# A change to a kernel

A Trainium2 kernel in Tile. Each change is traced through the code before it is run; then its result is given, and at the end why.

## The inputs

From the reference program:

~~~python
D_MODEL = 1024
BATCH = 1
SEQ = 2048
DEPTH = 1
GRID_W = 64
CTX_LEN = 256
D_MIX = D_MODEL
D_ATTN = D_MIX // 2
D_POOL = D_MIX - D_ATTN
MLA_HEADS = 4
QK_NOPE_DIM = 128
QK_ROPE_DIM = 64
QK_HEAD_DIM = QK_NOPE_DIM + QK_ROPE_DIM
V_HEAD_DIM = D_ATTN // MLA_HEADS
Q_LORA_RANK = 256
KV_LORA_RANK = 128
ROPE_AXIS_DIM = QK_ROPE_DIM // 2
ROPE_BASE = 10000.0
POOL_WINDOWS = (2, 4, 8, 16)
POOL_GROUPS = len(POOL_WINDOWS)
POOL_GROUP_DIM = D_POOL // POOL_GROUPS
Q_BLOCK = 128
NORM_EPS = 1e-6
OFF_CQ = 0
OFF_CKV = OFF_CQ + Q_LORA_RANK
OFF_KR = OFF_CKV + KV_LORA_RANK
OFF_GA = OFF_KR + QK_ROPE_DIM
OFF_PIN = OFF_GA + D_ATTN
OFF_GP = OFF_PIN + D_POOL
D_IN_PROJ = OFF_GP + D_POOL
kernel_name = "hymba_mla_pool_adaln_prefix"
_drawn_inputs = setup_inputs
def setup_inputs(seed: int = 0) -> dict:
    key = jax.random.key(seed)
    ks = jax.random.split(key, 20)
    f32 = jnp.float32
    nrm = lambda k, shape, s: jax.random.normal(k, shape, f32) * s
    return {
        "x": nrm(ks[0], (BATCH, SEQ, D_MODEL), 1.0),
        "c": nrm(ks[1], (BATCH, D_MODEL), 1.0),
        "ctx": nrm(ks[2], (BATCH, CTX_LEN, D_MODEL), 1.0),
        "c_ctx": nrm(ks[3], (D_MODEL,), 1.0),
        "w_mod": nrm(ks[4], (DEPTH, D_MODEL, 3 * D_MODEL), 0.5 * D_MODEL ** -0.5),
        "b_mod": nrm(ks[5], (DEPTH, 3 * D_MODEL), 0.02),
        "norm_g": 1.0 + nrm(ks[6], (DEPTH, D_MODEL), 0.1),
        "w_in": nrm(ks[7], (DEPTH, D_MODEL, D_IN_PROJ), D_MODEL ** -0.5),
        "q_lora_g": 1.0 + nrm(ks[8], (DEPTH, Q_LORA_RANK), 0.1),
        "w_uq": nrm(ks[9], (DEPTH, Q_LORA_RANK, MLA_HEADS * QK_HEAD_DIM), Q_LORA_RANK ** -0.5),
        "kv_lora_g": 1.0 + nrm(ks[10], (DEPTH, KV_LORA_RANK), 0.1),
        "w_ukv": nrm(ks[11], (DEPTH, KV_LORA_RANK, MLA_HEADS * (QK_NOPE_DIM + V_HEAD_DIM)), KV_LORA_RANK ** -0.5),
        "q_norm_g": 1.0 + nrm(ks[12], (DEPTH, QK_HEAD_DIM), 0.1),
        "k_norm_g": 1.0 + nrm(ks[13], (DEPTH, QK_HEAD_DIM), 0.1),
        "w_pool": nrm(ks[14], (DEPTH, POOL_GROUPS, POOL_GROUP_DIM, POOL_GROUP_DIM), POOL_GROUP_DIM ** -0.5),
        "pool_scale": 1.0 + nrm(ks[15], (DEPTH, D_POOL), 0.1),
        "w_out": nrm(ks[16], (DEPTH, D_MIX, D_MODEL), D_MIX ** -0.5),
    }
def setup_inputs(seed=0):
    import zlib
    import numpy as np
    out = dict(_drawn_inputs(seed))
    spreads = {}
    factors = {'ctx': 8.0,
     'c_ctx': 8.0,
     'b_mod': 5.518,
     'norm_g': 2.944,
     'q_lora_g': 8.0,
     'w_uq': 4.885,
     'kv_lora_g': 8.0,
     'q_norm_g': 8.0,
     'k_norm_g': 8.0,
     'pool_scale': 4.402}
    for name, (base, spread) in spreads.items():
        noise = np.random.default_rng([zlib.crc32(name.encode()), seed]).standard_normal(out[name].shape)
        drawn = base * np.exp(spread * noise) if base else spread * noise
        out[name] = __import__('jax').numpy.asarray(drawn.astype(out[name].dtype))
    for name, factor in factors.items():
        out[name] = (out[name] * factor).astype(out[name].dtype)
    return out
~~~

## The kernel

This version passes the check below.

~~~python
from contextlib import ExitStack
import concourse.bass as bass
import concourse.tile as tile
from concourse import mybir
from concourse.masks import make_identity
from concourse._compat import with_exitstack
F32 = mybir.dt.float32
F32R = mybir.dt.float32r
AF = mybir.ActivationFunctionType
ALU = mybir.AluOpType
AX = mybir.AxisListType
S, L, D = 2048, 256, 1024
KT = D // 128
H = 4
DN, DR, DV = 128, 64, 128
DQK = DN + DR
QR = 256
NTOK = 448
HB = 256
NKEY = L + S
NJ = NKEY // 128
EPS = 1e-6
SCALE = DQK ** -0.5
KW, VW = 768, 1152
CHUNKS = ((0, 512), (512, 512), (1024, 512), (1536, 512), (2048, 256))
G_A, G_PIN, G_P = 448, 960, 1472
@with_exitstack
def tile_hybrid_block(ctx: ExitStack, tc: tile.TileContext, x, c, cx, c_ctx, w_mod, b_mod, norm_g,
                      w_in, q_lora_g, w_uq, kv_lora_g, w_ukv, q_norm_g, k_norm_g, w_pool,
                      pool_scale, w_out, rope_t, edge_t, out):
    nc = tc.nc
    x, cx, out = x[0], cx[0], out[0]
    w_mod, w_in, w_uq, w_ukv, w_pool, w_out = (w[0] for w in (w_mod, w_in, w_uq, w_ukv, w_pool, w_out))
    b_mod, norm_g, q_lora_g, kv_lora_g = b_mod[0], norm_g[0], q_lora_g[0], kv_lora_g[0]
    q_norm_g, k_norm_g, pool_scale, c = q_norm_g[0], k_norm_g[0], pool_scale[0], c[0]
    cst = ctx.enter_context(tc.tile_pool(name="cst", bufs=1))
    sb = ctx.enter_context(tc.tile_pool(name="sb", bufs=1))
    sm = ctx.enter_context(tc.tile_pool(name="sm", bufs=3))
    ps = ctx.enter_context(tc.tile_pool(name="ps", bufs=1, space=bass.MemoryType.PSUM))
    dr = ctx.enter_context(tc.tile_pool(name="dr", bufs=1, space=bass.MemoryType.DRAM))
    BUFS = {"W": 5, "B": 8, "M": 6, "T": 10, "U": 5}
    PBUFS = {"A": 5, "X": 2, "O": 1}
    uid = [0]
    def nm(s):
        uid[0] += 1
        return f"{s}{uid[0]}"
    def st(tag, shape, dt=F32):
        return sb.tile([128] + list(shape), dt, tag=tag, bufs=BUFS[tag], name=nm(tag))
    def pt(tag, cols=512):
        return ps.tile([128, cols], F32, tag=tag, bufs=PBUFS[tag], name=nm("p" + tag))
    def small(n, tag):
        return sm.tile([128, n], F32, tag=tag, name=nm(tag))
    def split(src, hi, lo):
        nc.scalar.activation(out=hi, in_=src, func=AF.Copy)
        nc.vector.tensor_tensor(out=lo, in0=src, in1=hi.bitcast(F32), op=ALU.subtract)
    def rsqrt_mean(ssq, n, k, tag):
        t = small(k, tag + "m")
        nc.vector.tensor_scalar(out=t, in0=ssq, scalar1=1.0 / n, scalar2=EPS, op0=ALU.mult, op1=ALU.add)
        r = small(k, tag + "r")
        nc.gpsimd.tensor_tensor(out=r, in0=t, in1=nhalf[:, :k], op=ALU.pow)
        return r
    kd = dr.tile([H, 3, 128, 3, KW], F32, name="kd")
    vd = dr.tile([H, 2, 128, 2, VW], F32, name="vd")
    qd = dr.tile([H, 128, S], F32, name="qd")
    qrd = dr.tile([2, 128, S], F32, name="qrd")
    gad = dr.tile([H, 128, S], F32, name="gad")
    brd = dr.tile([2, H, 128, S], F32, name="brd")
    gated = dr.tile([D], F32, name="gated")
    rvd = dr.tile([16, 512], F32, name="rvd")
    ident = cst.tile([128, 128], F32, name="ident")
    make_identity(nc, ident)
    nhalf = cst.tile([128, 8], F32, name="nhalf")
    nc.vector.memset(nhalf, -0.5)
    junk = cst.tile([128, D], mybir.dt.bfloat16, name="junk")
    ones = cst.tile([128, 1], F32, name="ones")
    nc.vector.memset(ones, 1.0)
    def to_cols(vecs, name):
        rows = st("T", [128])
        n = 0
        for v in vecs:
            k = v.shape[0] // 128
            nc.sync.dma_start(out=rows[n:n + k, :], in_=v.rearrange("(a b) -> a b", b=128))
            n += k
        p = pt("X")
        nc.tensor.transpose(p[:, :n], rows[0:n, :], ident[0:n, 0:n])
        col = cst.tile([128, n], F32, name=name)
        nc.vector.tensor_copy(out=col, in_=p[:, :n])
        return col
    ccol = to_cols((c, c_ctx), "ccol")
    sc = cst.tile([128, 16], F32, name="sc")
    nc.scalar.activation(out=sc, in_=ccol, func=AF.Silu)
    half_src = {"c": (cx, 0)}
    for i in range(8):
        half_src[i] = (x, i * HB)
    xt = {}
    def load_x(hf):
        src, t0 = half_src[hf]
        t = st("B", [2, D])
        xt[hf] = t
        for k in range(2):
            nc.sync.dma_start(out=t[:, k], in_=src[t0 + k * 128:t0 + (k + 1) * 128, :])
            ssq = small(1, "xs")
            nc.scalar.activation(out=junk, in_=t[:, k], func=AF.Square, accum_out=ssq)
            r = rsqrt_mean(ssq, D, 1, "x")
            nc.vector.tensor_scalar(out=t[:, k], in0=t[:, k], scalar1=r, scalar2=None, op0=ALU.mult)
    scv = sc.rearrange("p (s k) -> p k s", k=KT)
    mcols = []
    for part in (1, 0):
        mp = [pt("A") for _ in range(2)]
        for k2 in range(KT // 2):
            wr = st("B", [2, D])
            nc.sync.dma_start(out=wr, in_=w_mod[k2 * 256:(k2 + 1) * 256, part * D:(part + 1) * D].rearrange("(k p) n -> p k n", p=128))
            for kk in range(2):
                k = 2 * k2 + kk
                for n in range(2):
                    nc.tensor.matmul(mp[n][0:2, :], lhsT=scv[:, k, :], rhs=wr[:, kk, n * 512:(n + 1) * 512],
                                     start=(k == 0), stop=(k == KT - 1))
        if part:
            load_x(0)
        mrow = st("M", [D])
        nc.scalar.copy(out=mrow[0:2, 0:512], in_=mp[0][0:2, :])
        nc.vector.tensor_copy(out=mrow[0:2, 512:1024], in_=mp[1][0:2, :])
        mc = pt("X")
        mcv = mc[:, 0:16].rearrange("p (k s) -> p k s", s=2)
        for k in range(KT):
            nc.tensor.transpose(mcv[:, k, :], mrow[0:2, k * 128:(k + 1) * 128], ident[0:2, 0:2])
        if part:
            col = to_cols((norm_g, b_mod, q_lora_g, kv_lora_g, q_norm_g[0:128], k_norm_g[0:128], pool_scale), "col")
            normc, bmc = col[:, 0:8], col[:, 8:32]
            qlc, kvlc, psc = col[:, 32:34], col[:, 34:35], col[:, 37:41]
        modc = cst.tile([128, KT, 2], F32, name=f"modc{part}")
        nc.vector.tensor_tensor(out=modc, in0=mcv, in1=bmc[:, part * 8:part * 8 + 8].unsqueeze(2).broadcast_to([128, KT, 2]),
                                op=ALU.add)
        mcols.append(modc)
    ac, shc = cst.tile([128, KT, 2], F32, name="ac"), mcols[1]
    nc.vector.scalar_tensor_tensor(out=ac, in0=mcols[0], scalar=1.0, in1=normc.unsqueeze(2).broadcast_to([128, KT, 2]),
                                   op0=ALU.add, op1=ALU.mult)
    FORDER = [(f, g) for g in range(H) for f in (G_PIN, G_P, G_A)]
    wq = []
    def load_w(n):
        f, g = FORDER[n % 12]
        raw = st("M", [KT, 128])
        nc.sync.dma_start(out=raw, in_=w_in[:, f + g * 128:f + (g + 1) * 128].rearrange("(k p) n -> p k n", p=128))
        w = st("B", [2, KT, 128], F32R)
        split(raw, w[:, 0], w[:, 1])
        wq.append(w)
    load_w(0)
    load_x(1)
    wth = [st("B", [2304], F32R) for _ in range(2)]
    wtl = st("W", [4608], F32R)
    wtok = [[w[:, 0:1792].rearrange("p (k n) -> p k n", k=4) for w in wth],
            [wtl[:, i * 1792:(i + 1) * 1792].rearrange("p (k n) -> p k n", k=4) for i in range(2)]]
    ukv = [[w[:, 1792:2304] for w in wth], [wtl[:, 3584 + i * 512:4096 + i * 512] for i in range(2)]]
    for kk in range(4):
        raw = st("M", [2, NTOK])
        nc.sync.dma_start(out=raw, in_=w_in[kk * 256:(kk + 1) * 256, 0:NTOK].rearrange("(k p) n -> p k n", p=128))
        k0 = kk % 2 * 2
        split(raw, wtok[0][kk // 2][:, k0:k0 + 2, :], wtok[1][kk // 2][:, k0:k0 + 2, :])
    uw_ = st("W", [4608], F32R)
    uq = [uw_[:, i * 1536:(i + 1) * 1536].rearrange("p (k n) -> p k n", k=2) for i in range(2)]
    wp_ = st("M", [2, H, 128], F32R)
    wph, wpl = wp_[:, 0], wp_[:, 1]
    raw = st("M", [H, 128])
    nc.sync.dma_start(out=raw, in_=w_pool.rearrange("g c d -> c g d"))
    split(raw, wph, wpl)
    raw = st("M", [H * 256])
    nc.sync.dma_start(out=raw, in_=w_ukv)
    nc.vector.tensor_scalar(out=raw, in0=raw, scalar1=kvlc, scalar2=None, op0=ALU.mult)
    for i in range(2):
        split(raw[:, i * 512:(i + 1) * 512], ukv[0][i], ukv[1][i])
    for k in range(2):
        raw = st("M", [H * DQK])
        nc.sync.dma_start(out=raw, in_=w_uq[k * 128:(k + 1) * 128, :])
        nc.vector.tensor_scalar(out=raw, in0=raw, scalar1=qlc[:, k:k + 1], scalar2=None, op0=ALU.mult)
        split(raw, uq[0][:, k, :], uq[1][:, k, :])
    gqk = cst.tile([128, 1], F32, name="gqk")
    nc.vector.tensor_tensor(out=gqk, in0=col[:, 35:36], in1=col[:, 36:37], op=ALU.mult)
    edge = cst.tile([128, 4, 16], F32, name="edge")
    nc.sync.dma_start(out=edge, in_=edge_t.partition_broadcast(128))
    gr = cst.tile([128, 2, 2, DR], F32, name="gr")
    for i, g in ((0, q_norm_g), (1, k_norm_g)):
        nc.sync.dma_start(out=gr[:, i, 0], in_=g[DN:].partition_broadcast(128))
        a, b = (gr[:, i, j].rearrange("p (a b c) -> p a b c", a=2, b=2) for j in range(2))
        for j in range(2):
            nc.vector.tensor_copy(out=b[:, :, j], in_=a[:, :, 1 - j])
    kg = gr[:, 1, 0]
    hT = {}
    def prod(hf):
        if hf not in xt:
            load_x(hf)
        t = xt.pop(hf)
        si = 1 if hf == "c" else 0
        hw = st("W", [2, KT, HB], F32R)
        hi, lo = hw[:, 0], hw[:, 1]
        hT[hf] = (hi, lo)
        for k2 in range(KT // 2):
            p = pt("X")
            pv = p.rearrange("p (k n) -> p k n", k=2)
            for kk in range(2):
                for k in range(2):
                    kt = k2 * 2 + kk
                    nc.tensor.transpose(pv[:, kk, k * 128:(k + 1) * 128], t[:, k, kt * 128:(kt + 1) * 128], ident)
            h = st("T", [2, HB])
            for kk in range(2):
                kt = k2 * 2 + kk
                nc.vector.tensor_scalar(out=h[:, kk, :], in0=pv[:, kk, :], scalar1=ac[:, kt, si:si + 1],
                                        scalar2=shc[:, kt, si:si + 1], op0=ALU.mult, op1=ALU.add)
            split(h, hi[:, k2 * 2:k2 * 2 + 2, :], lo[:, k2 * 2:k2 * 2 + 2, :])
            yield
    def tok(hf, k):
        hi, lo = hT[hf]
        is_c = hf == "c"
        c0 = QR if is_c else 0
        if not is_c:
            cs = st("U", [2, DR])
            nc.sync.dma_start(out=cs, in_=rope_t[hf * 2 + k])
            tab = st("U", [4, DR])
            nc.gpsimd.tensor_tensor(out=tab.rearrange("p (a b) d -> p a b d", a=2), in0=gr,
                                    in1=cs.unsqueeze(1).broadcast_to([128, 2, 2, DR]), op=ALU.mult)
        if True:
            j = k if is_c else 2 + hf * 2 + k
            t0 = 0 if is_c else hf * HB + k * 128
            ksl = slice(k * 128, (k + 1) * 128)
            p = pt("A")
            n = 0
            for kt in range(KT):
                wh, wl = (w[kt // 4][:, kt % 4, c0:NTOK] for w in wtok)
                for a, b in ((hi, wh), (hi, wl), (lo, wh)):
                    nc.tensor.matmul(p[:, c0:NTOK], lhsT=a[:, kt, ksl], rhs=b, start=(n == 0), stop=(n == 23))
                    n += 1
            u = st("T", [NTOK])
            nc.scalar.copy(out=u[:, c0:NTOK], in_=p[:, c0:NTOK])
            ssq = small(3, "us")
            for i, (a, b) in enumerate(((0, 256), (256, 384), (384, 448))):
                if i or not is_c:
                    nc.scalar.activation(out=junk[:, a:b], in_=u[:, a:b], func=AF.Square, accum_out=ssq[:, i:i + 1])
            rkv = rsqrt_mean(ssq[:, 1:2], 128, 1, "kv")
            nc.vector.tensor_scalar(out=u[:, 256:384], in0=u[:, 256:384], scalar1=rkv, scalar2=None, op0=ALU.mult)
            kr = sm.tile([128, DR], F32, tag="krp", bufs=2, name=nm("kr"))
            if is_c:
                nc.gpsimd.tensor_tensor(out=kr, in0=u[:, 384:448], in1=kg, op=ALU.mult)
            else:
                rq = rsqrt_mean(ssq[:, 0:1], QR, 1, "cq")
                nc.vector.tensor_scalar(out=u[:, 0:256], in0=u[:, 0:256], scalar1=rq, scalar2=None, op0=ALU.mult)
                kr2 = sm.tile([128, DR], F32, tag="krq", bufs=2, name=nm("kr2"))
                nc.gpsimd.tensor_tensor(out=kr, in0=u[:, 384:448], in1=tab[:, 2, :], op=ALU.mult)
                uv = u[:, 384:448].rearrange("p (a b c) -> p a b c", a=2, b=2)
                sv = tab[:, 3, :].rearrange("p (a b c) -> p a b c", a=2, b=2)
                kv2 = kr2.rearrange("p (a b c) -> p a b c", a=2, b=2)
                for b in range(2):
                    nc.gpsimd.tensor_tensor(out=kv2[:, :, b, :], in0=uv[:, :, 1 - b, :], in1=sv[:, :, b, :], op=ALU.mult)
                nc.gpsimd.tensor_tensor(out=kr, in0=kr, in1=kr2, op=ALU.add)
            yield
            first = 2 if is_c else 0
            tp = pt("X")
            for i in range(first, 3):
                nc.tensor.transpose(tp[:, i * 128:(i + 1) * 128], u[:, i * 128:(i + 1) * 128], ident)
            lh, ll = st("T", [3, 128], F32R), st("T", [3, 128], F32R)
            tv = tp[:, 0:384].rearrange("p (i n) -> p i n", i=3)
            split(tv[:, first:], lh[:, first:], ll[:, first:])
            yield
            kvp = [pt("A") for _ in range(2)]
            for b in range(2):
                for n, (a, w) in enumerate(((lh, 0), (lh, 1), (ll, 0))):
                    nc.tensor.matmul(kvp[b], lhsT=a[:, 2, :], rhs=ukv[w][b],
                                     start=(n == 0), stop=(n == 2))
            sk = small(H, "sk")
            vh, vl = st("T", [H, 128], F32R), st("T", [H, 128], F32R)
            kn = st("T", [H, 128])
            krs = st("U", [H, DR])
            for b in range(2):
                v4 = kvp[b].rearrange("p (h n) -> p h n", h=2)
                for i in range(2):
                    nc.scalar.activation(out=junk[:, 0:128], in_=v4[:, i, 0:128], func=AF.Square,
                                         accum_out=sk[:, 2 * b + i:2 * b + i + 1])
                split(v4[:, :, 128:256], vh[:, 2 * b:2 * b + 2, :], vl[:, 2 * b:2 * b + 2, :])
            nc.vector.tensor_scalar(out=sk, in0=sk, scalar1=ssq[:, 2:3], scalar2=None, op0=ALU.add)
            rk = rsqrt_mean(sk, DQK, H, "k")
            for b in range(2):
                v4 = kvp[b].rearrange("p (h n) -> p h n", h=2)
                nc.vector.tensor_tensor(out=kn[:, 2 * b:2 * b + 2, :], in0=v4[:, :, 0:128],
                                        in1=rk[:, 2 * b:2 * b + 2].unsqueeze(2).broadcast_to([128, 2, 128]),
                                        op=ALU.mult)
            nc.vector.tensor_tensor(out=krs, in0=kr.unsqueeze(1).broadcast_to([128, H, DR]),
                                    in1=rk.unsqueeze(2).broadcast_to([128, H, DR]), op=ALU.mult)
            kt_, ksl2 = j // 6, slice((j % 6) * 128, (j % 6 + 1) * 128)
            vt_, vsl = j // 9, slice((j % 9) * 128, (j % 9 + 1) * 128)
            nc.sync.dma_start(out=vd[:, vt_, :, 0, vsl].rearrange("h p n -> p h n"), in_=vh.bitcast(F32))
            nc.sync.dma_start(out=vd[:, vt_, :, 1, vsl].rearrange("h p n -> p h n"), in_=vl.bitcast(F32))
            if not is_c:
                qs = st("M", [H, DQK])
                qsf = qs.rearrange("p h n -> p (h n)")
                sqq = small(H, "sq")
                for b in range(2):
                    qp = pt("A")
                    n = 0
                    for i in range(2):
                        for a, w in ((lh, 0), (lh, 1), (ll, 0)):
                            nc.tensor.matmul(qp[:, 0:384], lhsT=a[:, i, :], rhs=uq[w][:, i, b * 384:(b + 1) * 384],
                                             start=(n == 0), stop=(n == 5))
                            n += 1
                    nc.scalar.copy(out=qsf[:, b * 384:(b + 1) * 384], in_=qp[:, 0:384])
                for h in range(H):
                    nc.scalar.activation(out=junk[:, 0:DQK], in_=qs[:, h, :], func=AF.Square, accum_out=sqq[:, h:h + 1])
                rq = rsqrt_mean(sqq, DQK, H, "q")
                nc.vector.tensor_tensor(out=qs, in0=qs, in1=rq.unsqueeze(2).broadcast_to([128, H, DQK]), op=ALU.mult)
                m1 = st("U", [H, DR])
                m2 = st("U", [H, DR])
                nc.gpsimd.tensor_tensor(out=m1, in0=qs[:, :, DN:], in1=tab[:, 0:1, :].broadcast_to([128, H, DR]),
                                        op=ALU.mult)
                for a in range(2):
                    for b in range(2):
                        o = a * 32 + b * 16
                        s = DN + a * 32 + (1 - b) * 16
                        nc.gpsimd.tensor_tensor(out=m2[:, :, o:o + 16], in0=qs[:, :, s:s + 16],
                                                in1=tab[:, 1:2, o:o + 16].broadcast_to([128, H, 16]), op=ALU.mult)
                nc.gpsimd.tensor_tensor(out=m1, in0=m1, in1=m2, op=ALU.add)
            yield
            tp = pt("X")
            for h in range(H):
                nc.tensor.transpose(tp[:, h * 128:(h + 1) * 128], kn[:, h, :], ident)
            kh, kl = st("T", [H, 128], F32R), st("T", [H, 128], F32R)
            khf, tpf = kh.rearrange("p h n -> p (h n)"), kl.rearrange("p h n -> p (h n)")
            nc.scalar.activation(out=khf, in_=tp, func=AF.Identity, scale=gqk)
            nc.vector.scalar_tensor_tensor(out=tpf, in0=tp, scalar=gqk, in1=khf.bitcast(F32),
                                           op0=ALU.mult, op1=ALU.subtract)
            nc.sync.dma_start(out=kd[:, kt_, :, 0, ksl2].rearrange("h p n -> p h n"), in_=kh.bitcast(F32))
            nc.sync.dma_start(out=kd[:, kt_, :, 1, ksl2].rearrange("h p n -> p h n"), in_=kl.bitcast(F32))
            tp = pt("X")
            for i in range(2):
                nc.tensor.transpose(tp[:, i * 128:(i + 1) * 128],
                                    krs[:, 2 * i:2 * i + 2, :].rearrange("p h n -> p (h n)"), ident)
            rh, rl = st("U", [2, 128], F32R), st("U", [2, 128], F32R)
            split(tp[:, 0:256].rearrange("p (i n) -> p i n", i=2), rh, rl)
            for b in range(2):
                for r, t in ((0, rh), (64, rl)):
                    nc.sync.dma_start(out=kd[b::2, kt_, r:r + 64, 2, ksl2].rearrange("h p n -> p h n"),
                                      in_=t[b * 64:(b + 1) * 64].bitcast(F32))
            if is_c:
                return
            tp = pt("X")
            for h in range(H):
                nc.tensor.transpose(tp[:, h * 128:(h + 1) * 128], qs[:, h, 0:DN], ident)
            qo = st("T", [H, 128])
            nc.scalar.copy(out=qo.rearrange("p h n -> p (h n)"), in_=tp)
            nc.sync.dma_start(out=qd[:, :, t0:t0 + 128].rearrange("h p n -> p h n"), in_=qo)
            tp = pt("X")
            for i in range(2):
                nc.tensor.transpose(tp[:, i * 128:(i + 1) * 128],
                                    m1[:, 2 * i:2 * i + 2, :].rearrange("p h n -> p (h n)"), ident)
            qro = st("U", [2, 128])
            nc.vector.tensor_copy(out=qro, in_=tp[:, 0:256].rearrange("p (i n) -> p i n", i=2))
            nc.sync.dma_start(out=qrd[:, :, t0:t0 + 128].rearrange("h p n -> p h n"), in_=qro)
    pinc = cst.tile([128, H, 16], F32, name="pinc")
    nc.vector.memset(pinc, 0.0)
    gpc = cst.tile([128, H, 8], F32, name="gpc")
    nc.vector.memset(gpc, 0.0)
    def feat_mm(n, halves, got):
        if n + 1 < 48:
            load_w(n + 1)
        w = wq.pop(0)
        p = pt("A")
        for i, hf in enumerate(halves):
            hi, lo = hT[hf]
            m = 0
            for kt in range(KT):
                for a, b in ((0, hi), (0, lo), (1, hi)):
                    nc.tensor.matmul(p[:, i * HB:(i + 1) * HB], lhsT=w[:, a, kt, :], rhs=b[:, kt, :],
                                     start=(m == 0), stop=(m == 23))
                    m += 1
            if i == 0:
                yield
        got.append(p)
    def feat(b):
        halves = (2 * b, 2 * b + 1)
        t0 = b * 512
        last = t0 + 512 == S
        o0 = max(t0 - 8, 0)
        o1 = S if last else t0 + 504
        a, e = o0 - t0 + 16, o1 - t0 + 16
        for g in range(H):
            got = []
            pin = st("T", [536])
            nc.gpsimd.tensor_copy(out=pin[:, 0:16], in_=pinc[:, g, :])
            yield from feat_mm(b * 12 + g * 3, halves, got)
            nc.scalar.copy(out=pin[:, 16:528], in_=got.pop())
            if last:
                nc.gpsimd.memset(pin[:, 528:536], 0.0)
            else:
                nc.gpsimd.tensor_copy(out=pinc[:, g, :], in_=pin[:, 512:528])
            rng = {g + 1: (a, e)}
            for m in range(g + 1, 1, -1):
                hh = 2 ** (m - 2)
                rng[m - 1] = (rng[m][0] - hh, rng[m][1] + hh)
            cur = pin
            for m in range(1, g + 2):
                lo_, hi_ = rng[m]
                nxt = st("T", [536])
                dl, dh = (1, 0) if m == 1 else (2 ** (m - 2), 2 ** (m - 2))
                nc.vector.tensor_tensor(out=nxt[:, lo_:hi_], in0=cur[:, lo_ - dl:hi_ - dl],
                                        in1=cur[:, lo_ + dh:hi_ + dh], op=ALU.add)
                cur = nxt
            if b == 0:
                nc.vector.tensor_tensor(out=cur[:, 16:24], in0=cur[:, 16:24], in1=edge[:, g, 0:8], op=ALU.mult)
            if last:
                nc.vector.tensor_tensor(out=cur[:, 520:528], in0=cur[:, 520:528], in1=edge[:, g, 8:16], op=ALU.mult)
            nc.vector.scalar_tensor_tensor(out=cur[:, a:e], in0=cur[:, a:e], scalar=1.0 / 2 ** (g + 1),
                                           in1=pin[:, a:e], op0=ALU.mult, op1=ALU.subtract)
            ph, pl = st("T", [536], F32R), st("T", [536], F32R)
            split(cur[:, a:e], ph[:, a:e], pl[:, a:e])
            yield
            gp = st("T", [520])
            nc.gpsimd.tensor_copy(out=gp[:, 0:8], in_=gpc[:, g, :])
            yield from feat_mm(b * 12 + g * 3 + 1, halves, got)
            nc.scalar.activation(out=gp[:, 8:520], in_=got.pop(), func=AF.Silu)
            if not last:
                nc.gpsimd.tensor_copy(out=gpc[:, g, :], in_=gp[:, 512:520])
            yield
            yield from feat_mm(b * 12 + g * 3 + 2, halves, got)
            ga = st("T", [512])
            nc.scalar.activation(out=ga, in_=got.pop(), func=AF.Silu)
            nc.sync.dma_start(out=gad[g, :, t0:t0 + 512], in_=ga)
            n0 = a
            while n0 < e:
                n1 = e if e - n0 <= 512 else n0 + 260
                pp = pt("O")
                for n, (w, r) in enumerate(((wph, ph), (wph, pl), (wpl, ph))):
                    nc.tensor.matmul(pp[:, 0:n1 - n0], lhsT=w[:, g, :], rhs=r[:, n0:n1],
                                     start=(n == 0), stop=(n == 2))
                bo = st("T", [512])
                nc.vector.scalar_tensor_tensor(out=bo[:, 0:n1 - n0], in0=pp[:, 0:n1 - n0], scalar=psc[:, g:g + 1],
                                               in1=gp[:, n0 - 8:n1 - 8], op0=ALU.mult, op1=ALU.mult)
                nc.sync.dma_start(out=brd[1, g, :, t0 + n0 - 16:t0 + n1 - 16], in_=bo[:, 0:n1 - n0])
                n0 = n1
            yield
    def gate_row():
        acc = st("M", [D])
        for k in range(KT):
            yield
            wr = st("M", [D])
            nc.sync.dma_start(out=wr, in_=w_mod[k * 128:(k + 1) * 128, 2 * D:3 * D])
            if k == 0:
                nc.vector.tensor_scalar(out=acc, in0=wr, scalar1=sc[:, 0:1], scalar2=None, op0=ALU.mult)
            else:
                nc.vector.scalar_tensor_tensor(out=acc, in0=wr, scalar=sc[:, k:k + 1], in1=acc,
                                               op0=ALU.mult, op1=ALU.add)
        yield
        g = st("M", [D])
        bm = st("M", [D])
        nc.sync.dma_start(out=bm[0:1, :], in_=b_mod[2 * D:3 * D].unsqueeze(0))
        for n in range(2):
            p = pt("X")
            nc.tensor.matmul(p[0:1, :], lhsT=ones, rhs=acc[:, n * 512:(n + 1) * 512], start=True, stop=True)
            nc.vector.tensor_tensor(out=g[0:1, n * 512:(n + 1) * 512], in0=p[0:1, :],
                                    in1=bm[0:1, n * 512:(n + 1) * 512], op=ALU.add)
        nc.sync.dma_start(out=gated.unsqueeze(0), in_=g[0:1, :])
    def run(*gens):
        for g in gens:
            for _ in g:
                pass
    def side(items):
        for it in items:
            if callable(it):
                it()
                yield
            else:
                yield from it()
    AT = (0, 1, 3, 5)
    KV_AT, ATT_AT, ATT_N = 76, 88, 3
    TOK_AT = dict(zip([(hf, k) for hf in (0, 1, "c", 2, 3, 4, 5, 6, 7) for k in range(2)],
                      (0, 4, 8, 12, 16, 20, 25, 30, 35, 40, 49, 54, 59, 64, 72, 75, 78, 81)))
    PROD_AT = {"c": (4, 2), 2: (20, 1), 4: (40, 2), 6: (64, 2)}
    GATE_AT = (30, 2)
    plan = {}
    for key, s0 in TOK_AT.items():
        g = tok(*key)
        for d in AT:
            plan.setdefault(s0 + d, []).insert(0, g)
    for hf, (s0, d) in PROD_AT.items():
        g = prod(hf)
        for i in range(4):
            plan.setdefault(s0 + d * i, []).append(g)
    g = gate_row()
    for i in range(10):
        plan.setdefault(GATE_AT[0] + GATE_AT[1] * i, []).append(g)
    K, V, qop = {}, {}, {}
    def load_k(h, tiles):
        for i in tiles:
            t = st("B", [3, KW], F32R)
            nc.sync.dma_start(out=t.bitcast(F32), in_=kd[h, i])
            K.setdefault(h, []).append(t)
    def load_v(h, tiles=(0, 1)):
        for i in tiles:
            t = st("B", [2, VW], F32R)
            nc.sync.dma_start(out=t.bitcast(F32), in_=vd[h, i])
            V.setdefault(h, []).append(t)
    qraw = {}
    def load_q(blk):
        h, qb = blk
        qn, qr = st("T", [512]), st("T", [512])
        rsl = slice(qb * 32, (qb + 1) * 32)
        nc.sync.dma_start(out=qn.rearrange("p (n r) -> p n r", n=16),
                          in_=qd[h].rearrange("p (n r) -> p n r", n=16)[:, :, rsl])
        r0 = (h % 2) * 64
        for i in range(2):
            nc.sync.dma_start(out=qr[i * 64:(i + 1) * 64, :].rearrange("p (n r) -> p n r", n=16),
                              in_=qrd[h // 2, r0:r0 + 64].rearrange("p (n r) -> p n r", n=16)[:, :, rsl])
        qraw[blk] = (qn, qr)
    def split_q(blk):
        h, qb = blk
        qn, qr = qraw.pop(blk)
        t = qslot[(h * 4 + qb) % 2]
        for a, raw in ((0, qn), (2, qr)):
            v = raw.rearrange("p (s n i r) -> p s i n r", s=2, n=4, i=2)
            tv = t.rearrange("p a (s i n r) -> p a s i n r", s=2, n=4, i=2)
            for s in range(2):
                split(v[:, s], tv[:, a, s], tv[:, a + 1, s])
        qop[blk] = t
    qslot, tbuf, pbuf = [], [], []
    blocks = [(h, qb) for h in range(H) for qb in range(4)]
    TP, RS = {}, {}
    def ksegs(c0, w):
        segs = []
        while w:
            i, o = divmod(c0, KW)
            n = min(w, KW - o)
            segs.append((i, o, n))
            c0, w = c0 + n, w - n
        return segs
    def scores(p, i):
        blk = blocks[p // 2]
        kt, q = K[blk[0]], qop[blk]
        q0 = (p % 2) * 256 + i * 128
        qs = slice(q0, q0 + 128)
        if i == 0:
            if p < 2:
                tbuf.append(st("W", [4, 2, NJ, 32]))
            TP[p] = tbuf[p % 2]
        mx = small(8, "mx")
        sp = []
        for n, (c0, w) in enumerate(CHUNKS):
            b = pt("A" if n < 4 else "X")
            s0 = 0
            for ki, o, sn in ksegs(c0, w):
                for m, (a, c) in enumerate(((0, 0), (0, 1), (1, 0), (2, 2), (3, 2))):
                    nc.tensor.matmul(b[:, s0:s0 + sn], lhsT=q[:, a, qs], rhs=kt[ki][:, c, o:o + sn],
                                     start=(m == 0), stop=(m == 4))
                s0 += sn
            nc.vector.reduce_max(mx[:, n:n + 1], b[:, :w], axis=AX.X)
            sp.append(b)
            if n < 4:
                yield
        ng = small(1, "nm")
        nc.vector.reduce_max(ng, mx[:, 0:5], axis=AX.X)
        nc.vector.tensor_scalar(out=ng, in0=ng, scalar1=-SCALE, scalar2=None, op0=ALU.mult)
        rs = small(5, f"rs{p % 2}{i}")
        for n, (c0, w) in enumerate(CHUNKS):
            e = st("T", [512])
            nc.scalar.activation(out=e[:, :w], in_=sp[n][:, :w], func=AF.Exp, bias=ng, scale=SCALE,
                                 accum_out=rs[:, n:n + 1])
            j0, j1 = c0 // 128, (c0 + w) // 128
            nc.vector.transpose(TP[p][:, :, i, j0:j1, :].rearrange("p q j b -> p j q b"),
                                e[:, :w].rearrange("p (j q b) -> p j q b", q=4, b=32))
        RS.setdefault(p // 2, []).append(rs)
        yield
    PT = {}
    def shuffle(p):
        src = TP.pop(p)
        if p < 2:
            pbuf.append(st("W", [4, 2, NJ, 32]))
        dst = pbuf[p % 2]
        for iq in range(4):
            for jq in range(4):
                nc.sync.dma_start(out=dst[32 * jq:32 * jq + 32, iq], in_=src[32 * iq:32 * iq + 32, jq])
        PT[p] = dst
    O = {}
    def pv(p):
        blk = blocks[p // 2]
        if p % 2 == 0:
            O[p // 2] = pt("O")
        o = O[p // 2][:, (p % 2) * 256:(p % 2) * 256 + 256]
        src = PT.pop(p).rearrange("p q i j b -> p (q i) j b")
        ts = []
        def halves(j2):
            t = st("M", [2, 2, 8, 32], F32R)
            s2 = src[:, :, 2 * j2:2 * j2 + 2, :].rearrange("p x j b -> p j x b")
            nc.scalar.activation(out=t[:, 0], in_=s2, func=AF.Copy)
            eng = nc.vector if j2 == 4 else nc.gpsimd
            eng.tensor_tensor(out=t[:, 1], in0=s2, in1=t[:, 0].bitcast(F32), op=ALU.subtract)
            ts.append(t)
        for j2 in range(NJ // 2):
            if j2 == 0:
                halves(0)
                halves(1)
            if j2 + 2 < NJ // 2:
                halves(j2 + 2)
            t = ts.pop(0)
            for jj in range(2):
                j = 2 * j2 + jj
                v = V[blk[0]][j // 9]
                vsl = slice((j % 9) * 128, (j % 9 + 1) * 128)
                for m, (a, c) in enumerate(((0, 0), (1, 0), (0, 1))):
                    nc.tensor.matmul(o, lhsT=v[:, a, vsl], rhs=t[:, c, jj], start=(j == 0 and m == 0),
                                     stop=(j == NJ - 1 and m == 2))
            yield
    def norm(n):
        h, qb = blocks[n]
        s4 = small(4, "s4")
        for i in range(4):
            nc.vector.reduce_sum(s4[:, i:i + 1], RS[n][i], axis=AX.X)
        nc.vector.reciprocal(out=s4, in_=s4)
        b = pt("X")
        nc.tensor.transpose(b[0:4, 0:128], s4, ident)
        rr = sm.tile([4, 128], F32, tag="rr", bufs=2, name=nm("rr"))
        nc.vector.tensor_copy(out=rr, in_=b[0:4, 0:128])
        nc.sync.dma_start(out=rvd[n].rearrange("(s n i r) -> s i n r", s=2, n=4, i=2)[0],
                          in_=rr[0:2].rearrange("i (n r) -> i n r", n=4))
        nc.sync.dma_start(out=rvd[n].rearrange("(s n i r) -> s i n r", s=2, n=4, i=2)[1],
                          in_=rr[2:4].rearrange("i (n r) -> i n r", n=4))
        rb = st("T", [512])
        nc.sync.dma_start(out=rb, in_=rvd[n].partition_broadcast(128))
        ga = st("T", [512])
        nc.sync.dma_start(out=ga, in_=gad[h, :, qb * 512:(qb + 1) * 512])
        nc.gpsimd.tensor_tensor(out=ga.rearrange("p (r n) -> p r n", n=16),
                                in0=ga.rearrange("p (r n) -> p r n", n=16),
                                in1=rb.rearrange("p (n r) -> p r n", n=16), op=ALU.mult)
        return ga
    def finish(n, gau):
        h, qb = blocks[n]
        br = st("T", [512])
        nc.vector.tensor_tensor(out=br.rearrange("p (r n) -> p r n", n=16),
                                in0=O.pop(n).rearrange("p (n r) -> p r n", n=16),
                                in1=gau.rearrange("p (r n) -> p r n", n=16), op=ALU.mult)
        nc.sync.dma_start(out=brd[0, h, :, qb * 512:(qb + 1) * 512], in_=br)
    wo = []
    def out_weights():
        for k2 in range(4):
            raw = st("B", [2, D])
            nc.sync.dma_start(out=raw, in_=w_out[k2 * 256:(k2 + 1) * 256, :].rearrange("(k p) n -> p k n", p=128))
            w = st("W", [2, 2, D], F32R)
            split(raw, w[:, 0], w[:, 1])
            wo.append(w)
    NP = 2 * len(blocks)
    def pv_all():
        for p in range(NP):
            if p % 2:
                gau = norm(p // 2)
            yield from pv(p)
            if p % 2:
                finish(p // 2, gau)
    LAG, PER = 22, 10
    pg = pv_all()
    def attn():
        done = 0
        for p in range(NP):
            if p % 2 == 0 and p // 2 + 1 < len(blocks):
                load_q(blocks[p // 2 + 1])
            gc = p * PER
            h = p // 8 + 1
            if h < H and p % 8 in (4, 5, 6):
                load_k(h, (p % 8 - 4,))
            for i in range(2):
                for _ in scores(p, i):
                    gc += 1
                    if gc % 20 == 15 and p // 2 + 1 < len(blocks):
                        split_q(blocks[p // 2 + 1])
                    while done < (gc - LAG) * 9 / PER:
                        next(pg)
                        done += 1
                    yield
            shuffle(p)
            if h < H and p % 8 == 7:
                load_v(h)
    run(prod(0), prod(1))
    load_x("c")
    load_x(2)
    at = attn()
    step = 0
    for b in range(4):
        if b:
            run(prod(2 * b + 1))
            if b < 3:
                load_x(2 * b + 2)
        for _ in feat(b):
            for g in plan.pop(step, ()):
                next(g, None)
            if step == KV_AT:
                load_k(0, (0, 1))
                load_v(0, (0,))
            if step == ATT_AT:
                load_k(0, (2,))
                load_q(blocks[0])
                load_v(0, (1,))
                qw = st("W", [2, 4, 512], F32R)
                qslot.extend(qw[:, i] for i in range(2))
                split_q(blocks[0])
            if step >= ATT_AT:
                for _ in range(ATT_N):
                    next(at)
            step += 1
    for _ in at:
        pass
    out_weights()
    for _ in pg:
        pass
    gb = st("M", [D])
    nc.sync.dma_start(out=gb, in_=gated.partition_broadcast(128))
    for t2 in range(8):
        t0 = t2 * HB
        br = st("B", [8, HB])
        nc.sync.dma_start(out=br, in_=brd[:, :, :, t0:t0 + HB].rearrange("a h p n -> p (a h) n"))
        bh, bl = st("B", [8, HB], F32R), st("B", [8, HB], F32R)
        split(br, bh, bl)
        for k in range(2):
            xr = st("M", [D])
            nc.sync.dma_start(out=xr, in_=x[t0 + k * 128:t0 + (k + 1) * 128, :])
            ksl = slice(k * 128, (k + 1) * 128)
            for n in range(2):
                nsl = slice(n * 512, (n + 1) * 512)
                b = pt("A")
                m = 0
                for kt in range(8):
                    w = wo[kt // 2]
                    for a, c in ((bh, 0), (bh, 1), (bl, 0)):
                        nc.tensor.matmul(b, lhsT=a[:, kt, ksl], rhs=w[:, c, kt % 2, nsl], start=(m == 0), stop=(m == 23))
                        m += 1
                o = st("T", [512])
                nc.vector.tensor_tensor(out=o, in0=b, in1=gb[:, nsl], op=ALU.mult)
                nc.gpsimd.tensor_tensor(out=xr[:, nsl], in0=o, in1=xr[:, nsl], op=ALU.add)
            nc.sync.dma_start(out=out[t0 + k * 128:t0 + (k + 1) * 128, :], in_=xr)
_INS = ['x', 'c', 'ctx', 'c_ctx', 'w_mod', 'b_mod', 'norm_g', 'w_in', 'q_lora_g', 'w_uq', 'kv_lora_g',
        'w_ukv', 'q_norm_g', 'k_norm_g', 'w_pool', 'pool_scale', 'w_out']
_TABS = ('rope_t', 'edge_t')
def _shape_tables():
    import numpy as np
    row = np.repeat(np.arange(S // 64, dtype=np.float32), 64)
    colp = np.tile(np.arange(64, dtype=np.float32), S // 64)
    inv = np.float32(10000.0) ** (-np.arange(16, dtype=np.float32) / np.float32(16))
    ar, ak = row[:, None] * inv, colp[:, None] * inv
    ang = np.concatenate([ar, ar, ak, ak], axis=-1).astype(np.float32)
    cos, sin = np.cos(ang).astype(np.float32), np.sin(ang).astype(np.float32)
    sin[:, 0:16] *= -1
    sin[:, 32:48] *= -1
    rope = np.stack([cos, sin], axis=1).reshape(16, 128, 2, DR)
    edge = np.ones((4, 16), np.float32)
    t = np.concatenate([np.arange(8), np.arange(S - 8, S)])
    for g in range(4):
        w = 2 ** (g + 1)
        cnt = np.clip(t - w // 2 + w, 0, S) - np.clip(t - w // 2, 0, S)
        edge[g] = (np.float32(w) / cnt.astype(np.float32)).astype(np.float32)
    return [np.ascontiguousarray(a) for a in (rope, edge.reshape(64))]
def kernel(**inputs):
    import numpy as _np
    import concourse.bacc as _bacc
    import concourse.tile as _tile
    from concourse import mybir as _mybir
    from concourse.bass_utils import run_bass_kernel_spmd as _run
    nc = _bacc.Bacc("TRN2", target_bir_lowering=False, num_devices=1, dynamic_dma_scratch_size=1024)
    arrays, args = {}, []
    vals = [(n, _np.ascontiguousarray(inputs[n])) for n in _INS]
    vals += list(zip(_TABS, _shape_tables()))
    for name, a in vals:
        arrays[f"in_{name}_dram"] = a
        args.append(nc.dram_tensor(f"in_{name}_dram", a.shape, _mybir.dt.from_np(a.dtype), kind="ExternalInput").ap())
    args.append(nc.dram_tensor("out_0_dram", (1, S, D), F32, kind="ExternalOutput").ap())
    with _tile.TileContext(nc, schedule_with_timeline_sim=True) as tc:
        tile_hybrid_block(tc, *args)
    r = _run(nc, [arrays], core_ids=[0])
    return r.results[0]["out_0_dram"]
~~~

## The check

Each version is built for the chip and then run in the instruction-level simulator with its race detector on. The run must end, and the outputs must be finite and agree with the reference within bounds. A version can fail by a data race, a semaphore race, a deadlock, NaN or inf, wrong values, a read of memory that it has not written, or a refusal by the build. The simulator fills memory that was never written with NaN and refuses most reads of bytes that still belong to an earlier tile. Tile gives a tile its slot at its first write; tiles of one tag take their slots in the order in which the code first writes them, while other ready work may be reordered; a deadlock over slots is found when the kernel is built.

## Change 1, to the kernel above

~~~diff
--- before.py
+++ after.py
@@ -466,10 +466,10 @@
             else:
                 yield from it()
     AT = (0, 1, 3, 5)
-    KV_AT, ATT_AT, ATT_N = 76, 88, 3
+    KV_AT, Q_AT, ATT_AT, ATT_N = 76, 83, 86, 3
     TOK_AT = dict(zip([(hf, k) for hf in (0, 1, "c", 2, 3, 4, 5, 6, 7) for k in range(2)],
-                      (0, 4, 8, 12, 16, 20, 25, 30, 35, 40, 49, 54, 59, 64, 72, 75, 78, 81)))
-    PROD_AT = {"c": (4, 2), 2: (20, 1), 4: (40, 2), 6: (64, 2)}
+                      (0, 4, 8, 12, 16, 20, 25, 30, 35, 40, 48, 52, 56, 60, 66, 70, 73, 76)))
+    PROD_AT = {"c": (4, 2), 2: (20, 1), 4: (40, 2), 6: (56, 2)}
     GATE_AT = (30, 2)
     plan = {}
     for key, s0 in TOK_AT.items():
@@ -687,7 +687,7 @@
             if step == KV_AT:
                 load_k(0, (0, 1))
                 load_v(0, (0,))
-            if step == ATT_AT:
+            if step == Q_AT:
                 load_k(0, (2,))
                 load_q(blocks[0])
                 load_v(0, (1,))
@@ -695,7 +695,7 @@
                 qslot.extend(qw[:, i] for i in range(2))
                 split_q(blocks[0])
             if step >= ATT_AT:
-                for _ in range(ATT_N):
+                for _ in range(min(ATT_N, 10 - (step - ATT_AT) * ATT_N)):
                     next(at)
             step += 1
     for _ in at:
~~~

### Trace

1. Hunks in order.
 - `Q_AT` = 83 is new, and `ATT_AT` moves from 88 to 86.
 - `TOK_AT` is earlier from `(4,0)` on: 48, 52, 56, 60, 66, 70, 73, 76. `PROD_AT[6]` starts at 56. Tags touched include W, T, U, M, PSUM A and X, and DRAM `kd`/`vd`/`qd`/`qrd`.
 - `load_k(0,(2,))`, `load_q`, `load_v(0,(1,))`, `qw` and `split_q` move to step 83.
 - The count of `next(at)` becomes `min(ATT_N, 10 - (step - ATT_AT) * ATT_N)`.

2. Step count: each `g` in `feat` yields 6 times, so each `b` has 24 steps and the loop runs 0..95. The calls to `at` number 3, 3, 3, 1 at steps 86..89. From step 90 the bound is -2 or less, and `range` is empty. That is ten, exactly two `scores` of five yields, so `at` pauses before `shuffle(0)`; `for _ in at` resumes it. `pv` pacing uses `gc`, not the step, so it does not shift.

3. Are the tokens' inputs there? `prod(6)` runs at 56, 58, 60, 62, and `(6,0)` starts at 66. `prod(4)` ends at 46, before 48. `run(prod(5))` comes before step 48, and `(5,0)` is at 56. `run(prod(7))` comes before step 72, and `(7,0)` is at 73. Every `hT[hf]` exists.

4. Are the DRAM reads after their writes? With `AT` = (0,1,3,5), `(7,1)` runs at 76, 77, 79, 81, so j=17 lands in `kd` and the last `qd`/`qrd` columns are issued at 81. The loads of K tile 2, V tile 1 and q come at 83. At 76, K tiles 0 and 1 need j up to 11, which is `(4,1)`, done at 57; V tile 0 needs j up to 8. Each write precedes its read in the code, so Tile's tracking makes the dependency.

5. Tag W, five slots. `wtl` and `uw_` are last read at 79 by `(7,1)`. At 56, hw4 and hw5 are live and one of hw2/hw3 is long finished, so hw6 has a slot. hw7 takes one of hw4/hw5 after `feat(2)`, whose tokens ended their first stage at 60. At 83 `qw` takes the remaining free slot. `tbuf[0]`, first written at 87, takes a slot of `wtl` or `uw_`. `pbuf[0]` and `tbuf[1]` now come after `feat(3)`, when hw6 and hw7 have no later readers. Demand falls here.

6. Tag B, eight slots. At 76: two `wth`, K0, K1, V0 and two feature weights, seven. `xt[7]` was consumed before 72. At 83 the `wth` tiles are past their last reader (79), so five K/V tiles plus two weights make seven, and `load_w` can still rotate.

7. PSUM A, five banks. At 86 (third yield of g=2) a feature bank is open and chunks 0..2 add three: four. At 87 chunk 3 and the exponentials finish, and the next query starts chunk 0. At 88 the feature bank plus chunks 0..3 make five. At 89 the exponentials release the four score banks. The feature bank's own completion does not wait on a sixth, so no cycle forms.

8. Tag T, ten slots. The first `next(at)` at 86 runs `load_q(blocks[1])`, and `split_q` comes at `gc` 15, now after the feature loop. Can two tiles held that long block `feat`? Held beside them are at most `ph`, `pl`, `gp`, `ga` and two `bo`: eight in all. `pin`, the chain of `nxt` and the `e` tiles drain through work needing no later T tile. Two slots are left even at that peak, and the chain keeps only `pin`, `cur`, `nxt` before `ph` exists. No cycle.

9. Do the denser tokens overfill T? `(6,1)` now straddles `prod(7)` with `lh`, `ll` live from 71 to 73; `h` rotates beside them. At 76: `ph pl gp u lh ll vh vl kn`, nine. At 57: `ph pl gp lh ll kn kh kl qo`, nine. Both are within ten.

10. Tags U and `krp`. At 76 `(7,1)` writes `cs`, `tab`, then `(7,0)` writes `krs`, `m1`, `m2`: with `tab` of `(7,0)` five stay live, since `cs` ends with `tab`. `krp` holds two. `qs` in M lives 76..78 and 79..81 without overlap.

11. Operands, engines and shapes are unchanged. `qslot` is filled at 83, before `scores` reads `qop[(0,0)]` at 86. The riskiest access is the early `load_k(0,(2,))` of `kd`; it is closed by `(7,1)` ending at 76 + 5 = 81 under `AT`. The slot counts leave little slack in T, which is the remaining doubt. The forecast is a pass.

Verdict before the run: it passes the check (chance of passing: 88 in 100).

### Result

The version passed the check.

## Why change 1 passed

A near version read memory that it had not written, or went out of bounds:

~~~text
RuntimeError: Attempt to read data for sbuf tensor W855_4620 (id: 677) accessed memory that's potentially conflicting with
  - W387_2079 (line 48, id: 317)
~~~

From that version to this one:

~~~diff
--- before.py
+++ after.py
@@ -470,5 +470,5 @@
     TOK_AT = dict(zip([(hf, k) for hf in (0, 1, "c", 2, 3, 4, 5, 6, 7) for k in range(2)],
                       (0, 4, 8, 12, 16, 20, 25, 30, 35, 40, 48, 52, 56, 60, 66, 70, 73, 76)))
-    PROD_AT = {"c": (4, 2), 2: (20, 1), 4: (40, 2), 6: (60, 2)}
+    PROD_AT = {"c": (4, 2), 2: (20, 1), 4: (40, 2), 6: (56, 2)}
     GATE_AT = (30, 2)
     plan = {}
~~~

The deciding place is half 6 at step 66. `plan` fills tokens with `.insert(0, g)` and producers with `.append(g)`, so within one step a token runs before a producer. `(6,0)` starts at 66, and its first stage reads all eight `kt` slices of `hT[6]`.

Here `6: (56, 2)` runs `prod(6)` at 56, 58, 60 and 62; each run writes two slices, so all are in place before 66.

The near version differs only in `6: (60, 2)`: runs at 60, 62, 64 and 66. At 66 the token comes first. `hT[hf] = (hi, lo)` was set on the first run, so the lookup succeeds, but slices 6 and 7 have not been written. No earlier write exists for Tile to order the read behind. The slot's old bytes belong to an earlier W tile, which fits the message: a read of `W855_4620` meets `W387_2079`, both of tag W. It names neither instruction, but the numbers come from `nm`: counting its calls in the near version in code order gives 855 to the `hw` tile of half 6 and 387 to that of half 3, which held the slot before.

The deciding rule comes from the code's order: a slice must be written in an earlier line of execution than its read. The stale-bytes refusal is the checker's. Before the change, runs at 64 to 70 preceded `(6,0)` at 72.

On a chip. No chip run of this version is shown, and a pass in the simulator leaves that open.

The trace in hindsight. The forecast was right. Step 3 decided it: "`prod(6)` runs at 56, 58, 60, 62, and `(6,0)` starts at 66" recounts correctly, and so do the starts of halves 4, 5 and 7. No step's conclusion is false, but step 8 has one false sentence: `pin` and the chain of `nxt` do not drain "through work needing no later T tile", since each add writes a new `nxt` and the last `cur` is released only by the split into `ph` and `pl`, all of tag T. Step 3's closing "Every `hT[hf]` exists" is weaker than its numbers, since the entry exists after the first of four runs. Step 11 named the `kd` load riskiest and left out the token-before-producer order in `plan`. The pass settles, for the checker, the slot doubts left in steps 8 and 9.

To carry over. When a change moves producer and consumer generators in one step table, check that the producer's last run falls before the consumer's first read, and on a shared step read the insertion order, because an entry set on the producer's first run does not show that the tile is full.
